# A change to a kernel

A Trainium2 kernel in Tile. Each change is traced through the code before it is run; then its result is given, and at the end why.

## The inputs

From the reference program:

~~~python
D_MODEL = 1024
BATCH = 1
SEQ = 4096
DEPTH = 1
D_MIX = D_MODEL
D_POOL = D_MIX // 4
POOL_WINDOWS = (2, 4, 8, 16)
N_POOL_GROUPS = len(POOL_WINDOWS)
POOL_GROUP = D_POOL // N_POOL_GROUPS
D_RWKV = D_MIX - D_POOL
HEAD_SIZE = 64
N_RWKV_HEADS = D_RWKV // HEAD_SIZE
D_DECAY_LORA = 64
D_AAA_LORA = 64
D_GATE_LORA = 128
D_RWKV_IN = 3 * D_RWKV + D_DECAY_LORA + D_AAA_LORA + D_GATE_LORA
D_IN = D_POOL + D_RWKV_IN
N_GROUPS = 4
EXPERTS_PER_GROUP = 8
N_EXPERTS = N_GROUPS * EXPERTS_PER_GROUP
TOP_K = 2
D_EXPERT = D_MODEL // 4
ROW_BLOCK = 128
LN_EPS = 1e-5
LNX_EPS = 64e-5
DEEPNORM_ALPHA = (2.0 * DEPTH) ** 0.25
DEEPNORM_BETA = (8.0 * DEPTH) ** -0.25
kernel_name = "hybrid_pool_rwkv7_hiermoe_deepnorm"
_drawn_inputs = setup_inputs
def setup_inputs(seed: int = 0) -> dict:
    key = jax.random.key(seed)
    ks = jax.random.split(key, 28)
    nrm = lambda k, shape, scale: jax.random.normal(k, shape, jnp.float32) * scale
    L = DEPTH
    return {
        "x": nrm(ks[0], (BATCH, SEQ, D_MODEL), 1.0),
        "w_in": nrm(ks[1], (L, D_MODEL, D_IN), D_MODEL ** -0.5),
        "pool_w": nrm(ks[2], (L, N_POOL_GROUPS, POOL_GROUP, POOL_GROUP), POOL_GROUP ** -0.5),
        "pool_scale": 1.0 + nrm(ks[3], (L, D_POOL), 0.1),
        "mu_shift": jax.random.uniform(ks[4], (L, D_RWKV_IN), jnp.float32),
        "w0": jnp.linspace(-6.0, -1.0, D_RWKV, dtype=jnp.float32)[None, :] + nrm(ks[5], (L, D_RWKV), 0.1),
        "w_up": nrm(ks[6], (L, D_DECAY_LORA, D_RWKV), 0.1),
        "a0": nrm(ks[7], (L, D_RWKV), 0.1),
        "a_up": nrm(ks[8], (L, D_AAA_LORA, D_RWKV), 0.1),
        "g_up": nrm(ks[9], (L, D_GATE_LORA, D_RWKV), D_GATE_LORA ** -0.5),
        "k_k": 0.85 + nrm(ks[10], (L, D_RWKV), 0.05),
        "k_a": 1.0 + nrm(ks[11], (L, D_RWKV), 0.05),
        "r_k": nrm(ks[12], (L, N_RWKV_HEADS, HEAD_SIZE), 0.1),
        "lnx_g": 1.0 + nrm(ks[13], (L, D_RWKV), 0.1),
        "lnx_b": nrm(ks[14], (L, D_RWKV), 0.01),
        "w_out": nrm(ks[15], (L, D_MIX, D_MODEL), D_MIX ** -0.5 * DEEPNORM_BETA),
        "ln1_g": 1.0 + nrm(ks[16], (L, D_MODEL), 0.05),
        "ln1_b": nrm(ks[17], (L, D_MODEL), 0.01),
        "router_group": nrm(ks[18], (L, D_MODEL, N_GROUPS), D_MODEL ** -0.5),
        "router_group_b": nrm(ks[19], (L, N_GROUPS), 0.01),
        "router_expert": nrm(ks[20], (L, D_MODEL, N_EXPERTS), D_MODEL ** -0.5),
        "router_expert_b": nrm(ks[21], (L, N_EXPERTS), 0.01),
        "exp_gate": nrm(ks[22], (L, N_EXPERTS, D_MODEL, D_EXPERT), D_MODEL ** -0.5),
        "exp_up": nrm(ks[23], (L, N_EXPERTS, D_MODEL, D_EXPERT), D_MODEL ** -0.5),
        "exp_down": nrm(ks[24], (L, N_EXPERTS, D_EXPERT, D_MODEL), D_EXPERT ** -0.5 * DEEPNORM_BETA),
        "ln2_g": 1.0 + nrm(ks[25], (L, D_MODEL), 0.05),
        "ln2_b": nrm(ks[26], (L, D_MODEL), 0.01),
    }
def setup_inputs(seed=0):
    import zlib
    import numpy as np
    out = dict(_drawn_inputs(seed))
    spreads = {}
    factors = {'w_up': 3.054,
     'a0': 4.183,
     'k_k': 20.528,
     'k_a': 3.122,
     'lnx_b': 8.0,
     'ln1_b': 3.724,
     'router_group_b': 21.635,
     'router_expert_b': 25.343,
     'ln2_b': 5.611}
    for name, (base, spread) in spreads.items():
        noise = np.random.default_rng([zlib.crc32(name.encode()), seed]).standard_normal(out[name].shape)
        drawn = base * np.exp(spread * noise) if base else spread * noise
        out[name] = __import__('jax').numpy.asarray(drawn.astype(out[name].dtype))
    for name, factor in factors.items():
        out[name] = (out[name] * factor).astype(out[name].dtype)
    return out
~~~

## The kernel

This version passes the check below. Parts that the changes do not touch are left out, as marked.

~~~python
import math
from contextlib import ExitStack
import concourse.bass as bass
from concourse import mybir
F32 = mybir.dt.float32
F32R = mybir.dt.float32r
I32 = mybir.dt.int32
AF = mybir.ActivationFunctionType
OP = mybir.AluOpType
PSUM = bass.MemoryType.PSUM
D = 1024
S = 4096
KD = D // 128
NPAIR = 6
SEG = 512
# ... lines 16 to 21 left out
def phase_project(tc, A, rkv, lora, mixT):
# ... lines 23 to 28 left out
    with ExitStack() as ctx:
        cst = ctx.enter_context(tc.tile_pool(name="pj_c", bufs=1))
        wst = ctx.enter_context(tc.tile_pool(name="pj_w", bufs=2))
        xp = ctx.enter_context(tc.tile_pool(name="pj_x", bufs=3))
        xtp = ctx.enter_context(tc.tile_pool(name="pj_xt", bufs=2))
        zp = ctx.enter_context(tc.tile_pool(name="pj_z", bufs=3))
        pacc = ctx.enter_context(tc.tile_pool(name="pj_acc", bufs=4, space=PSUM))
        ptr = ctx.enter_context(tc.tile_pool(name="pj_tr", bufs=3, space=PSUM))
        ident = cst.tile([128, 128], F32, name="pj_id")
        identity(nc, ident)
# ... lines 39 to 60 left out
        H = 16
# ... lines 62 to 69 left out
        wpool = ctx.enter_context(tc.tile_pool(name="pj_wr", bufs=1))
        for g in range(2):
# ... lines 72 to 74 left out
            def load_x(t):
                hi = xtp.tile([128, KD, SEG], F32R, name="xhi")
                lo = xtp.tile([128, KD, SEG], F32R, name="xlo")
                for q in range(QS):
                    xq = xp.tile([128, D], F32, name="xq")
                    nc.sync.dma_start(xq, x[t * SEG + q * 128:t * SEG + (q + 1) * 128, :])
                    qs = slice(q * 128, (q + 1) * 128)
                    for k0 in range(0, KD, 4):
                        pt = ptr.tile([128, 4, 128], F32, name="pt")
                        for k in range(4):
                            nc.tensor.transpose(pt[:, k, :], xq[:, (k0 + k) * 128:(k0 + k + 1) * 128], ident)
                        nc.scalar.activation(hi[:, k0:k0 + 4, qs], pt, AF.Copy)
                        nc.vector.tensor_tensor(lo[:, k0:k0 + 4, qs], pt, hi[:, k0:k0 + 4, qs].bitcast(F32),
                                                op=OP.subtract)
                xts[t] = (hi, lo)
            load_x(0)
            whi, wlo = [], []
            for i, (kind, c0, ix) in enumerate(ct):
# ... lines 93 to 100 left out
            for t in range(NT):
                if t + 1 < NT:
                    load_x(t + 1)
                xhi, xlo = xts.pop(t)
                later = {}
                for i, (kind, c0, ix) in enumerate(ct):
                    if i in later:
                        later.pop(i)()
# ... lines 109 to 113 left out
                    tok = slice(t * SEG, (t + 1) * SEG)
                    if kind == "p":
                        zb = zp.tile([128, H + SEG], F32, name="pzb", bufs=1)
                        nc.gpsimd.tensor_copy(zb[:, :H], pcar[:, ix, :])
                        nc.scalar.activation(zb[:, H:], ps, AF.Copy)
                        nc.gpsimd.tensor_copy(pcar[:, ix, :], zb[:, SEG:])
                        W = H + SEG
                        a = zp.tile([128, W], F32, name="pa", bufs=1)
                        b = zp.tile([128, W], F32, name="pb", bufs=1)
                        nc.vector.tensor_tensor(a[:, 1:], zb[:, 1:], zb[:, :W - 1], op=OP.add)
                        if ix == 0:
                            nc.vector.tensor_tensor(b[64:, 3:], a[64:, 3:], a[64:, 1:W - 2], op=OP.add)
                            nc.vector.tensor_copy(b[:64, 3:], a[:64, 3:])
                        else:
                            nc.vector.tensor_tensor(b[:, 3:], a[:, 3:], a[:, 1:W - 2], op=OP.add)
                            nc.vector.tensor_tensor(a[:, 7:], b[:, 7:], b[:, 3:W - 4], op=OP.add)
                            nc.vector.tensor_tensor(b[64:, 15:], a[64:, 15:], a[64:, 7:W - 8], op=OP.add)
# ... lines 131 to 138 left out
                        def mix(ix=ix, m=m, tok=tok):
                            pp = pacc.tile([128, SEG], F32, name="acc")
                            nc.tensor.matmul(pp, lhsT=pw[:, ix, :], rhs=m, start=True, stop=True)
                            po = zp.tile([128, SEG], F32, name="po", bufs=1)
                            nc.scalar.activation(po, pp, AF.Copy, scale=psc[:, ix:ix + 1])
                            nc.sync.dma_start(mixT[ix * 128:(ix + 1) * 128, tok], po)
# ... lines 145 to 148 left out
                    nc.scalar.activation(zm[:, 1:], ps, AF.Copy, scale=muc[:, ix:ix + 1])
# ... lines 150 to 156 left out
                        nc.scalar.activation(zo[:64], zo[:64], AF.Tanh)
                    else:
                        nc.scalar.activation(zo, zo, AF.Tanh, scale=0.5)
                        nc.vector.tensor_scalar(zo, zo, 0.5, 0.5, op0=OP.mult, op1=OP.add)
                    zh = zp.tile([128, 2, SEG], F32R, name="zh", bufs=1)
                    nc.scalar.activation(zh[:, 0, :], zo, AF.Copy)
                    nc.vector.tensor_tensor(zh[:, 1, :], zo, zh[:, 0, :].bitcast(F32), op=OP.subtract)
                    nc.sync.dma_start(lora[ix - 18][:, :, tok], zh.bitcast(F32))
TT = 256
NC = TT // 64
# ... lines 167 to 187 stand in the diff
        def load(n):
            t, g = divmod(n, 2)
            u = units[n] = {}
            tok = slice(t * TT, (t + 1) * TT)
            def get(j):
                x = u["rkv"[j]] = (un if j == 2 else ld).tile([128, 3, TT], F32, name="ld_" + "rkv"[j])
                nc.sync.dma_start(x, rkv[j][:, 3 * g:3 * g + 3, tok])
            get(0)
            get(1)
            if g == 0:
# ... lines 198 to 206 left out
        lo, up = slice(0, 64), slice(64, 128)
        rc, ac = (lo, up), (up, lo)
        def split(name, src):
# ... lines 210 to 215 left out
            nc.scalar.activation(h, w, AF.Copy)
            nc.vector.tensor_tensor(l, w, h.bitcast(F32), op=OP.subtract)
            if n == 64:
                nc.vector.memset(l[64:].bitcast(F32), 0.0)
            return h, l
        brief = ctx.enter_context(ExitStack())
        stg = brief.enter_context(tc.tile_pool(name="rw_w", bufs=1))
        first = load(0)
        for _ in first:
            pass
# ... lines 226 to 232 stand in the diff
        nc.vector.memset(ones2, 0.0)
        nc.vector.memset(avg, 0.0)
        for h, hs in enumerate((lo, up)):
            nc.vector.memset(ones[hs, hs], 1.0)
            nc.vector.memset(ones2[hs, h:h + 1], 1.0)
            nc.vector.memset(avg[hs, hs], 1.0 / 64)
        nc.vector.tensor_tensor(cen, ident, avg, op=OP.subtract)
        masks = []
        for j in range(2):
            mask = cst.tile([128, 128], F32, name=f"mask{j}")
            nc.gpsimd.memset(mask, 1.0)
            for hs in (lo, up):
                for cs, b in ((ac[j], -1), (rc[j], 0)):
                    nc.gpsimd.affine_select(out=mask[hs, cs], in_=mask[hs, cs], compare_op=OP.is_ge, fill=0.0, base=b,
                                            pattern=[[1, 64]], channel_multiplier=-1)
            masks.append(mask)
        smask = cst.tile([128, NC, 64], F32, name="smask")
# ... lines 250 to 263 left out
        rows = stg.tile([len(vecs) * NPAIR, 128], F32, name="rows")
        for i, m in enumerate(vecs):
            ap = A[m] if len(A[m].shape) == 2 else A[m].rearrange("l h d -> l (h d)")
            nc.sync.dma_start(rows[i * NPAIR:(i + 1) * NPAIR], ap.rearrange("l (c p) -> (l c) p", p=128))
        ps = ptr.tile([128, len(vecs), NPAIR], F32, name="tr")
        nc.tensor.transpose(ps.rearrange("p a b -> p (a b)"), rows, ident[:len(vecs) * NPAIR, :len(vecs) * NPAIR])
# ... lines 270 to 272 left out
        ka1 = cst.tile([128, NPAIR], F32, name="ka1")
        for x in (hw0, ha0, ka2):
            nc.vector.tensor_scalar(x, x, 0.5, None, op0=OP.mult)
        nc.vector.tensor_scalar(ka1, ka2, -1.0, 1.0, op0=OP.mult, op1=OP.add)
        P65 = cst.tile([128, CP, 65], F32, name="p65")
        nc.vector.memset(P65[:, :, 0:1], 1.0)
        def zeroed(name, shape, n):
            out = []
            for i in range(n):
                t = cst.tile(shape, F32, name=f"{name}{i}")
# ... lines 283 to 291 stand in the diff
        ch = ctx.enter_context(tc.tile_pool(name="rw_h", bufs=2))
        po = ctx.enter_context(tc.tile_pool(name="rw_o", bufs=1))
        def gate(t):
            lor[t][2] = ld.tile([128, 2, TT], F32R, name="lgt")
            nc.sync.dma_start(lor[t][2].bitcast(F32), lora[1][:, :, t * TT:(t + 1) * TT])
            yield
        flat = lambda x: x.rearrange("p a b -> p (a b)")
        ck = lambda x: flat(x).rearrange("p (c t) -> p c t", t=64)
        half = lambda x, j: x.rearrange("p (q j) t -> p q j t", j=2)[:, :, j]
        trio = lambda dt=F32: ptr.tile([128, 3, 128], dt, name="tr")
        duo = lambda: ptr.tile([128, 2, TT], F32, name="tr")
        def prep(n):
            t, g = divmod(n, 2)
            u = units[n]
            r, k = u["r"], u["k"]
            lw, la, _ = lor[t]
            thw = pr.tile([128, 3, TT], F32, name="thw")
            tha = pr.tile([128, 3, TT], F32, name="tha")
            kx = pr.tile([128, 3, TT], F32, name="kx")
            sq = pr.tile([128, 3, TT], F32, name="sq")
            for p in range(3):
                q = 3 * g + p
                qs = slice(q * 128, q * 128 + 128)
                ps = duo()
                for i, (w, x) in enumerate(((wup, lw), (aup, la))):
# ... lines 317 to 319 left out
                nc.scalar.activation(tha[:, p, :], ps[:, 1, :], AF.Tanh, bias=ha0[:, q:q + 1], scale=0.5)
                yield
            nc.scalar.activation(thw, thw, AF.Copy, bias=1.0)
            yield
            for p in range(3):
                q = 3 * g + p
                nc.scalar.activation(kx[:, p, :], k[:, p, :], AF.Copy, scale=kkc[:, q:q + 1])
            yield
            nc.scalar.activation(sq, kx, AF.Square)
            yield
            for p in range(3):
                nc.vector.tensor_tensor_scan(thw[:, p, :], flat(smask), thw[:, p, :], 0.0, op0=OP.mult, op1=OP.add)
            yield
            rt = po.tile([128, 3, TT], F32, name="ysq")[:2]
# ... lines 334 to 340 stand in the diff
            yield
            rn = pr.tile([96, 32], F32, name="rn", bufs=2)
            for f in range(2):
# ... lines 344 to 352 stand in the diff
            pc = u["pc"] = un.tile([128, CP], F32, name="pc", bufs=4)
            nc.scalar.activation(pc, P65[:, :, 64], AF.Copy)
            yield
            nc.scalar.activation(pin, ck(thw), AF.Exp, scale=CDEC)
            yield
            k2 = u["k2"] = thw
            for p in range(3):
                q = 3 * g + p
                nc.scalar.activation(k2[:, p, :], tha[:, p, :], AF.Identity, bias=ka1[:, q:q + 1], scale=ka2[:, q:q + 1])
            yield
            AR = u["AR"] = un.tile([128, CP, 128], F32, name="ar")
            for j in range(2):
                nc.vector.tensor_tensor(half(AR, j)[:, :, rc[j]], half(ck(r), j), half(P65, j)[:, :, 1:], op=OP.mult)
                yield
            for j in range(2):
                nc.vector.tensor_tensor(half(AR, j)[:, :, ac[j]], half(ck(kx), j), half(P65, j)[:, :, :64], op=OP.mult)
                yield
            nc.vector.scalar_tensor_tensor(tha, tha, 1.0, kx, op0=OP.add, op1=OP.mult)
            yield
# ... lines 372 to 394 stand in the diff
            g = n % 2
            u = units[n]
            r, v, k2 = u["r"], u["v"], u["k2"]
            for p in range(3):
                q = 3 * g + p
                nc.vector.scalar_tensor_tensor(k2[:, p, :], r[:, p, :], rkc[:, q:q + 1], k2[:, p, :],
                                               op0=OP.mult, op1=OP.mult)
            yield
            bv = u["bv"] = un.tile([128, 3, TT], F32, name="bv", bufs=4)
            for p0, m in ((0, 2), (2, 1)):
                ps = duo()
                for p in range(m):
                    nc.tensor.matmul(ps[:, p, :], lhsT=ones, rhs=k2[:, p0 + p, :], start=True, stop=True)
                nc.vector.tensor_tensor(bv[:, p0:p0 + m, :], ps[:, :m, :], v[:, p0:p0 + m, :], op=OP.mult)
                yield
        def invert(n, rn):
            e = nc.gpsimd
            G = pr.tile([96, 32, 32], F32, name="gi")
            for f in range(2):
                for b in range(2):
                    o = slice(b * 32, b * 32 + 32)
                    q = f * 48 + b * 24
                    nc.sync.dma_start(G[q:q + 24], gsc[n].rearrange("h i s t -> (h i) s t")[:, o, o])
            Dh = units[n]["D"] = pr.tile([96, 16, 32], F32, name="db", bufs=2)
            e.tensor_tensor(Dh, eye, rn.unsqueeze(1).to_broadcast([96, 16, 32]), op=OP.mult)
            e.tensor_tensor(G, G, rn.unsqueeze(1).to_broadcast([96, 32, 32]), op=OP.mult)
            tmp = pr.tile([96, 256], F32, name="tmp")
            for x in range(31):
                a, b = x // 2 + 1, 31 - x
                tm = tmp[:, :a * b].rearrange("p (a b) -> p a b", b=b)
                e.tensor_tensor(tm, Dh[:, :a, x:x + 1].to_broadcast([96, a, b]),
                                G[:, x, x + 1:].unsqueeze(1).to_broadcast([96, a, b]), op=OP.mult)
# ... lines 427 to 545 stand in the diff
            nc.scalar.activation(ysq, Y, AF.Square)
            yield
            nc.vector.tensor_reduce(ss, ysq, axis=mybir.AxisListType.X, op=OP.add)
            yield
            va = po.tile([128, NH], F32, name="va")
            yi = po.tile([128, NH], I32, name="yi")
            ra = po.tile([128, NH], F32, name="ra")
            tm = po.tile([128, NH], F32, name="tm")
            nc.vector.tensor_scalar(va, ss, 1.0 / 64, 64e-5, op0=OP.mult, op1=OP.add)
            nc.vector.tensor_scalar(yi, va.bitcast(I32), 1, None, op0=OP.arith_shift_right)
            nc.vector.tensor_scalar(ra.bitcast(I32), yi, -1.0, float(0x5f3759df), op0=OP.mult, op1=OP.add)
            yield
            for _ in range(3):
# ... lines 559 to 563 left out
            nc.vector.tensor_tensor(Y, Y, ra.unsqueeze(2).to_broadcast([128, NH, 64]), op=OP.mult)
            yield
            yT = po.tile([128, 3, TT], F32, name="yT")
            for p in range(3):
                q = 3 * g + p
                ps = ptr.tile([128, TT], F32, name="tr")
                for c in range(NC // 2):
                    nc.tensor.transpose(ps[:, c * 128:c * 128 + 128], flat(Y[:, 6 * c + 2 * p:6 * c + 2 * p + 2, :]), ident)
# ... lines 572 to 575 left out
            for p0, m in ((0, 2), (2, 1)):
                ps = duo()
                for p in range(m):
                    q = 3 * g + p0 + p
                    for i, (a, b) in enumerate(((0, 0), (0, 1), (1, 0))):
                        nc.tensor.matmul(ps[:, p, :], lhsT=gup[a][:, q * 128:q * 128 + 128], rhs=lor[t][2][:, b, :],
                                         start=i == 0, stop=i == 2)
                nc.vector.tensor_tensor(yT[:, p0:p0 + m, :], yT[:, p0:p0 + m, :], ps[:, :m, :], op=OP.mult)
                if p0:
                    nc.sync.dma_start(mixT[256 + 384 * g:256 + 384 * g + 384, t * TT:(t + 1) * TT]
                                      .rearrange("(a p) t -> p a t", p=128), yT)
                    units.pop(n)
                yield
        pieces = []
# ... lines 590 to 602 stand in the diff
            if n % 2 == 0:
                put(gate(n // 2), ST * (n + 1), GATE)
            put(prep(n), ST * (n - 2), PREP)
            put(bonus(n), ST * (n - 2), BONUS)
# ... lines 607 to 614 stand in the diff
NG = 4
EG = 8
CAP = 4096
PAD = 128
BPE = CAP // 128
LAG = 1
BATCHES = [4] * 7 + [3, 1]
GIVEN = [4] * 2 + [3] * 14 + [2] * 16
def bcast_row(ap, n):
    return bass.AP(tensor=ap.tensor, offset=ap.offset, ap=[[0, 128], [1, n]])
def phase_out(tc, A, mixT, hrow, acc, tab, firstd, pland):
    nc = tc.nc
    x = A["x"].rearrange("b s d -> (b s) d")
    with ExitStack() as ctx:
        wop = ctx.enter_context(tc.tile_pool(name="o_wo", bufs=1))
        cst = ctx.enter_context(tc.tile_pool(name="o_c", bufs=1))
        wst = ctx.enter_context(tc.tile_pool(name="o_w", bufs=2))
        mp = ctx.enter_context(tc.tile_pool(name="o_m", bufs=3))
        hp = ctx.enter_context(tc.tile_pool(name="o_h", bufs=3))
        sm = ctx.enter_context(tc.tile_pool(name="o_s", bufs=2))
        pacc = ctx.enter_context(tc.tile_pool(name="o_pa", bufs=4, space=PSUM))
        ptr = ctx.enter_context(tc.tile_pool(name="o_pt", bufs=2, space=PSUM))
        prt = ctx.enter_context(tc.tile_pool(name="o_pr", bufs=2, space=PSUM))
# ... lines 638 to 640 left out
        def load(q):
# ... lines 642 to 646 left out
            nc.scalar.activation(mh, m, AF.Copy)
# ... lines 648 to 654 left out
        for k in range(KD):
# ... lines 656 to 659 left out
            nc.scalar.activation(h, ws, AF.Copy)
# ... lines 661 to 663 left out
        ident = cst.tile([128, 128], F32, name="o_id")
        identity(nc, ident)
        before = cst.tile([128, 128], F32, name="before")
# ... lines 667 to 683 left out
        ii = cst.tile([128, NE], I32, name="ii")
        nc.gpsimd.iota(ii, pattern=[[1, NE]], base=0, channel_multiplier=0)
        iof = cst.tile([128, NE], F32, name="iof")
        nc.vector.tensor_copy(iof, ii)
# ... lines 688 to 703 left out
        def first(QB, eq, pos, n):
            t = sm.tile([128, QB, n], F32, name=f"first{n}")
            nc.vector.tensor_tensor(t, eq, iom[:, EG - n:].unsqueeze(1).to_broadcast([128, QB, n]), op=OP.mult)
            nc.vector.tensor_reduce(pos, t, axis=mybir.AxisListType.X, op=OP.min)
            nc.vector.tensor_scalar(pos, pos, float(n), None, op0=OP.add)
        def onehot(QB, out, pos, n):
            nc.vector.tensor_tensor(out, iof[:, :n].unsqueeze(1).to_broadcast([128, QB, n]),
                                    pos.unsqueeze(2).to_broadcast([128, QB, n]), op=OP.is_equal)
# ... lines 712 to 731 left out
        def plan():
# ... lines 733 to 735 left out
            sq = [128, NE, NE]
            nc.vector.tensor_tensor(gt, key.unsqueeze(1).to_broadcast(sq), key.unsqueeze(2).to_broadcast(sq), op=OP.is_gt)
# ... lines 738 to 782 left out
        def route(q0, QB, L):
            q1 = lambda t: t.unsqueeze(2)
# ... lines 785 to 789 left out
            gmb = q1(gm).to_broadcast([128, QB, NG])
# ... lines 791 to 800 left out
            nc.vector.tensor_tensor(el, L[:, :, NG:].rearrange("p q (g e) -> p q g e", e=EG),
                                    G1.unsqueeze(3).to_broadcast([128, QB, NG, EG]), op=OP.mult)
# ... lines 803 to 805 left out
            for s in range(2):
# ... lines 807 to 809 left out
                nc.vector.tensor_tensor(eq, es, q1(m).to_broadcast([128, QB, EG]), op=OP.is_equal)
# ... lines 811 to 819 left out
            W = sm.tile([128, QB, 2], F32, name="W")
# ... lines 821 to 825 left out
            nc.vector.reciprocal(W[:, :, 0], den)
            nc.vector.tensor_tensor(W[:, :, 1], W[:, :, 0], d, op=OP.mult)
            E = [sm.tile([128, QB, NE], F32, name=f"E{s}") for s in range(2)]
            for s in range(2):
                nc.vector.tensor_tensor(E[s].rearrange("p q (g e) -> p q g e", e=EG),
                                        G1.unsqueeze(3).to_broadcast([128, QB, NG, EG]),
                                        O[s].unsqueeze(2).to_broadcast([128, QB, NG, EG]), op=OP.mult)
            both = sm.tile([128, QB, NE], F32, name="both")
# ... lines 834 to 844 left out
            row = sm.tile([128, 2, QB, 2], I32, name="row")
            for s in range(2):
# ... lines 847 to 853 left out
                for q in range(QB):
                    nc.gpsimd.iota(row[:, s, q, 0:1], pattern=[[0, 1]], base=(q0 + q) * 128, channel_multiplier=1)
                nc.vector.tensor_copy(row[:, s, :, 1].bitcast(F32), W[:, :, s])
                for q in range(QB):
                    st = nc.gpsimd.indirect_dma_start(
                        out=tab, out_offset=bass.IndirectOffsetOnAxis(ap=ids[:, s, q, :], axis=0),
                        in_=row[:, s, q, :], in_offset=None)
                    for other in scat:
                        tc.declare_no_dep(st.ins, other.ins, reason="another place of the table")
                    scat.append(st)
            if q0 + QB == NQ - BATCHES[-1]:
# ... lines 865 to 867 left out
        def product(q, n):
            mh, ml, xt, h = state[q]
            ns = slice(n * 512, n * 512 + 512)
            ps = pacc.tile([128, 512], F32, name="o_ps")
            for k in range(KD):
                for i, (a, w) in enumerate(((mh, wh), (ml, wh), (mh, wl))):
# ... lines 874 to 876 left out
        def norm(q):
# ... lines 878 to 882 left out
            nc.scalar.activation(ah, h, AF.Copy, scale=ALPHA)
            nc.sync.dma_start(acc[t0:t0 + 128, :], ah)
        def turn(q):
            h = state[q][3]
            hT = hp.tile([128, KD, 128], F32, name="hT")
            for k0 in range(0, KD, 4):
                pt = ptr.tile([128, 4, 128], F32, name="o_pt")
                for k in range(4):
                    nc.tensor.transpose(pt[:, k, :], h[:, (k0 + k) * 128:(k0 + k + 1) * 128], ident)
                nc.scalar.activation(hT[:, k0:k0 + 4, :], pt, AF.Copy)
            state[q] = hT
        def logits(q):
            hT = state.pop(q)
            if q in begin:
                state["L"] = q, begin[q], sm.tile([128, begin[q], NG + NE], F32, name="L")
            q0, QB, L = state["L"]
# ... lines 899 to 901 left out
            nc.vector.tensor_tensor(L[:, q - q0, :], pl, br, op=OP.add)
            if q == q0 + QB - 1:
                state["route"] = route(q0, QB, L)
                next(state["route"])
        begin = {sum(BATCHES[:i]): n for i, n in enumerate(BATCHES)}
        for q in range(NQ + LAG + 1):
# ... lines 908 to 916 left out
            if 0 <= q - LAG - 1 < NQ:
                if q - LAG - 1 in begin and q > LAG + 1:
                    next(state["route"])
                logits(q - LAG - 1)
        next(state["route"])
        tc.no_sync_barrier()
        plan()
def ln_rows(nc, sm, h, leps, g, b):
    st = sm.tile([128, 2, 6], F32, name="ln_st")
    for n in range(2):
        nc.vector.bn_stats(st[:, n, :], h[:, n * 512:n * 512 + 512])
    mv = sm.tile([128, 2], F32, name="ln_mv")
    nc.vector.bn_aggr(mv, st)
    rs = sm.tile([128, 1], F32, name="ln_rs")
    nc.scalar.activation(rs, mv[:, 1:2], AF.Ln, bias=leps)
    nc.scalar.activation(rs, rs, AF.Exp, scale=-0.5)
    nc.vector.scalar_tensor_tensor(h, h, mv[:, 0:1], g, op0=OP.subtract, op1=OP.mult)
    nc.vector.scalar_tensor_tensor(h, h, rs, b, op0=OP.mult, op1=OP.add)
DE = 256
NF = DE // 128
def phase_moe(tc, A, hrow, acc, tab, firstd, pland):
# ... lines 938 to 944 left out
    with ExitStack() as ctx:
        cst = ctx.enter_context(tc.tile_pool(name="m_c", bufs=1))
        wst = ctx.enter_context(tc.tile_pool(name="m_ws", bufs=4))
        wsp = [ctx.enter_context(tc.tile_pool(name=f"m_w{i}", bufs=1)) for i in range(2)]
        xp = ctx.enter_context(tc.tile_pool(name="m_x", bufs=2))
        hp = ctx.enter_context(tc.tile_pool(name="m_h", bufs=2))
        pg = ctx.enter_context(tc.tile_pool(name="m_pg", bufs=3, space=PSUM))
        py = ctx.enter_context(tc.tile_pool(name="m_py", bufs=3, space=PSUM))
        ptr = ctx.enter_context(tc.tile_pool(name="m_pt", bufs=2, space=PSUM))
        ident = cst.tile([128, 128], F32, name="m_id")
        identity(nc, ident)
# ... lines 956 to 959 left out
        one = lambda ap: ap.rearrange("e p k f -> (e p) k f")
        shape = {"g": [128, KD, DE], "u": [128, KD, DE], "d": [128, NF, D]}
        def fetch(r, behind=()):
# ... lines 963 to 969 left out
            eng2.dma_start(ix[:, :GIVEN[r]], one(te[ds2, :, :GIVEN[r], :]))
            hi, lo = {}, {}
            for n, src in (("g", wg), ("u", wu), ("d", wd)):
                hi[n] = wsp[r % 2].tile(shape[n], F32R, name="wh_" + n)
                lo[n] = wsp[r % 2].tile(shape[n], F32R, name="wl_" + n)
                half = shape[n][1] // 2
                for s in (slice(0, half), slice(half, 2 * half)):
                    w = wst.tile([128, half, shape[n][2]], F32, name="ws")
                    eng.dma_start(w, one(src[ds, :, s, :]))
                    with ExitStack() as es:
                        for ins in behind:
                            es.enter_context(tc.issue_after(ins))
                        nc.scalar.activation(hi[n][:, s], w, AF.Copy)
                        nc.vector.tensor_tensor(lo[n][:, s], w, hi[n][:, s].bitcast(F32), op=OP.subtract)
            return ix, hi, lo
# ... lines 985 to 992 left out
        def turn(xg, store):
            for k0 in range(0, KD, 4):
                pt = ptr.tile([128, 4, 128], F32, name="m_pt")
                for k in range(4):
                    nc.tensor.transpose(pt[:, k, :], xg[:, (k0 + k) * 128:(k0 + k + 1) * 128], ident)
                store(slice(k0, k0 + 4), pt)
        last = []
        def rows(r, ix):
            xh = xp.tile([128, KD, KM * 128], F32R, name="xh", bufs=1)
            xl = xp.tile([128, KD, KM * 128], F32R, name="xl", bufs=1)
            for b in range(GIVEN[r]):
                bs = slice(b * 128, (b + 1) * 128)
                def store(ks, pt):
                    last[:] = [nc.scalar.activation(xh[:, ks, bs], pt, AF.Copy).ins,
                               nc.vector.tensor_tensor(xl[:, ks, bs], pt, xh[:, ks, bs].bitcast(F32),
                                                       op=OP.subtract).ins]
                turn(gather(ix[:, b]), store)
            return xh, xl
        def hidden(r, hi, lo, xh, xl):
            N = 128 * GIVEN[r]
            out = []
            for f in range(NF):
                fs = slice(f * 128, (f + 1) * 128)
                ps = []
                for n in "gu":
                    p = pg.tile([128, 512], F32, name="p_gu")
                    for k in range(KD):
                        for i, (a, c) in enumerate(((hi[n], xh), (hi[n], xl), (lo[n], xh))):
# ... lines 1021 to 1028 left out
                nc.scalar.activation(a[:, :N], sg[:, :N], AF.Copy)
# ... lines 1030 to 1032 left out
        def weigh(ps, ix):
            y = hp.tile([128, D], F32, name="y")
            for n, p in enumerate(ps):
                nc.scalar.activation(y[:, n * 512:n * 512 + 512], p, AF.Copy, scale=ix[:, 1:2].bitcast(F32))
            scatter(ix, y)
        def down(r, ix, hi, lo, hid):
            ps = {}
            def part(j, f):
                b, n = divmod(j, 2)
# ... lines 1042 to 1044 left out
                for i, (x, w) in enumerate(((a, hi), (c, hi), (a, lo))):
# ... lines 1046 to 1057 left out
        x = rows(0, cur[0])
        for r in range(NE):
            ix, hi, lo = cur
            if r + 1 < NE:
                cur = fetch(r + 1, list(last))
            hid = hidden(r, hi, lo, *x)
            if r + 1 < NE:
                x = rows(r + 1, cur[0])
            down(r, ix, hi, lo, hid)
        n = nc.values_load(orow[0:1, 0, 2:3], min_val=0, max_val=128)
        with tc.For_i(0, n) as i:
# ... lines 1069 to 1073 left out
            for m, src in (("g", wg), ("u", wu), ("d", wd)):
                w[m] = wsp[0].tile(shape[m], F32R, name="wh_" + m).bitcast(F32)
                eng.dma_start(w[m], one(src[bass.ds(er, 1)]))
            xT = xp.tile([128, KD, KM * 128], F32R, name="xh", bufs=1).bitcast(F32)
            turn(gather(ix), lambda ks, pt: nc.scalar.activation(xT[:, ks, :128], pt, AF.Copy))
            hid = hp.tile([128, KM * 128], F32, name="sg")
            for f in range(NF):
                fs = slice(f * 128, (f + 1) * 128)
# ... lines 1082 to 1099 left out
def phase_final(tc, A, acc, out):
    nc = tc.nc
    o = out.rearrange("b s d -> (b s) d")
    with ExitStack() as ctx:
        cst = ctx.enter_context(tc.tile_pool(name="f_c", bufs=1))
        hp = ctx.enter_context(tc.tile_pool(name="f_h", bufs=24))
        sm = ctx.enter_context(tc.tile_pool(name="f_s", bufs=3))
# ... lines 1107 to 1113 left out
        for n in GROUPS:
            st = sm.tile([128, n, 2, 6], F32, name="f_st")
            mv = sm.tile([128, n, 2], F32, name="f_mv")
            rs = sm.tile([128, n], F32, name="f_rs")
            mr = sm.tile([128, n], F32, name="f_mr")
            hs = []
            for i in range(n):
                h = hp.tile([128, D], F32, name="f_h")
                nc.sync.dma_start(h, acc[(t + i) * 128:(t + i + 1) * 128, :])
                for c in range(2):
                    nc.vector.bn_stats(st[:, i, c, :], h[:, c * 512:c * 512 + 512])
                nc.vector.bn_aggr(mv[:, i, :], st[:, i])
                hs.append(h)
            nc.scalar.activation(rs, mv[:, :, 1], AF.Ln, bias=leps)
            nc.scalar.activation(rs, rs, AF.Exp, scale=-0.5)
            nc.vector.scalar_tensor_tensor(mr, mv[:, :, 0], -1.0, rs, op0=OP.mult, op1=OP.mult)
            for i, h in enumerate(hs):
                nc.scalar.activation(h, h, AF.Identity, bias=mr[:, i:i + 1], scale=rs[:, i:i + 1])
# ... lines 1132 to 1135 left out
def body(tc, A, out):
    with tc.tile_pool(name="dram", bufs=1, space=bass.MemoryType.DRAM) as dp:
# ... lines 1138 to 1140 left out
        gsc = dp.tile([NU, 2, CP, 64, 64], F32, name="d_gsc")
        dsc = dp.tile([NU, 2 * 2 * CP, 32, 32], F32, name="d_dsc")
# ... lines 1143 to 1149 left out
        phase_rwkv(tc, A, rkv, lora, mixT, gsc, dsc, rsc)
# ... lines 1151 to 1173 left out
~~~

## The check

Each version is built for the chip and then run in the instruction-level simulator with its race detector on. The run must end, and the outputs must be finite and agree with the reference within bounds. A version can fail by a data race, a semaphore race, a deadlock, NaN or inf, wrong values, a read of memory that it has not written, or a refusal by the build. The simulator fills memory that was never written with NaN and refuses most reads of bytes that still belong to an earlier tile. Tile gives a tile its slot at its first write; tiles of one tag take their slots in the order in which the code first writes them, while other ready work may be reordered; a deadlock over slots is found when the kernel is built. The race detector takes semaphore waits and drains, with what follows from them, as order. Queue order serves between TensorE's matmuls and transposes, except in the row-tile case below; on another engine it does not order a compute instruction's write after an earlier compute instruction's read, whatever the distance. It also counts as data races, when nothing orders them, two engines on one PSUM bank and 32-partition quadrant, reads included; two matmuls from different row tiles of one tiling mode into one bank and quadrant; and two Pool instructions in which different Q7 cores both read or both write the same 16 partitions, the cores being counted from each operand's start partition. A wait on an engine's compute instruction covers its earlier compute instructions. Most reads of SBUF or PSUM bytes last written under another tensor's name are refused, padding included.

## Change 1, to the kernel above

~~~diff
--- before.py
+++ after.py
@@ -167,21 +167,22 @@
 NU = 2 * (S // TT)
 CP = 3 * NC
 ST = 24 * NC
-LOAD = [12.75, 81.25]
-GATE = [-59.5]
-PREP = [-71.75, -71.0, -70.25, -68.0, -66.5, -66.5, -56.75, -55.25, -55.25, -55.25, -46.25, -31.0, -21.0, -21.0, -21.0, -8.75, -8.75, -8.75, -6.0, 1.25, 1.25, 1.25, 1.25, 20.25, 21.0, 21.0, 21.0, 21.0, 21.0, 21.0, 21.25, 30.75]
-BONUS = [6.0, 22.75, 23.25]
-MERGE = [40.75, 87.0, 106.75, 106.75, 117.5, 117.5]
-POST = [28.75, 35.0, 35.0, 37.25, 57.75, 76.0, 86.0, 113.25, 113.25, 115.5, 118.25, 152.5, 155.75]
-AHEAD = [4.5, 9.0]
-CHUNK = [11.5, 26.25, 30.5, 31.75, 40.25]
+LOAD = [2, 81]
+GATE = [-59]
+PREP = [-71, -70, -69, -66, -64, -60, -57, -54, -53, -52, -45, -44, -40, -36, -23, -21, -18, -15, -12, -10, -6, -4, -2, -1, 0, 4, 12, 28, 36, 38]
+BONUS = [2, 18, 19]
+MERGE = [52, 70, 74, 74, 84, 84]
+POST = [4, 12, 13, 20, 24, 28, 36, 49, 50, 51, 60, 66, 67]
+TAIL = [-4]
+VALUES = [-27]
+CHUNK = [0, 8, 16]
 def phase_rwkv(tc, A, rkv, lora, mixT, gsc, dsc, rsc):
     nc = tc.nc
     with ExitStack() as ctx:
         cst = ctx.enter_context(tc.tile_pool(name="rw_c", bufs=1))
         ld = ctx.enter_context(tc.tile_pool(name="rw_l", bufs=2))
         un = ctx.enter_context(tc.tile_pool(name="rw_u", bufs=3))
-        ptr = ctx.enter_context(tc.tile_pool(name="rw_pt", bufs=4, space=PSUM))
+        ptr = ctx.enter_context(tc.tile_pool(name="rw_pt", bufs=3, space=PSUM))
         pch = ctx.enter_context(tc.tile_pool(name="rw_pc", bufs=1, space=PSUM))
         units = {}
         lor = {}
@@ -226,7 +227,7 @@
         ident = cst.tile([128, 128], F32, name="rw_id")
         identity(nc, ident)
         ones = cst.tile([128, 128], F32, name="ones")
-        ones2 = cst.tile([128, 2], F32, name="ones2")
+        ones2 = cst.tile([128, 128], F32, name="ones2")
         cen = cst.tile([128, 128], F32, name="cen")
         avg = cst.tile([128, 128], F32, name="avg")
         nc.vector.memset(ones, 0.0)
@@ -283,9 +284,9 @@
                 (nc.gpsimd if len(out) % 2 else nc.vector).memset(t, 0.0)
                 out.append(t)
             return out
-        Us = zeroed("ut", [128, 2, CP, 64], 2)
-        RSs = [cst.tile([128, 6, 64], F32, name=f"rs{i}") for i in range(3)]
-        Ss = [zeroed(f"st{g_}", [128, 3, 128], 2) for g_ in range(2)]
+        Us = zeroed("ut", [128, 2, CP // 2, 64], 2)
+        RSs = [cst.tile([128, 2, 2, 3, 64], F32, name=f"rs{i}") for i in range(3)]
+        Ss = [zeroed(f"st{g_}", [128, 3, 64], 2) for g_ in range(2)]
         brief.close()
         ctx.enter_context(tc.manual_schedule())
         pr = ctx.enter_context(tc.tile_pool(name="rw_p", bufs=1))
@@ -334,7 +335,7 @@
             for p0, m in ((0, 2), (2, 1)):
                 ps = duo()
                 for p in range(m):
-                    nc.tensor.matmul(ps[:2, p, :], lhsT=ones2, rhs=sq[:, p0 + p, :], start=True, stop=True)
+                    nc.tensor.matmul(ps[:, p, :], lhsT=ones2, rhs=sq[:, p0 + p, :], start=True, stop=True)
                 nc.scalar.activation(rt[:, p0:p0 + m, :], ps[:2, :m, :], AF.Copy)
                 yield
             nc.sync.dma_start(rsc[n], rt)
@@ -344,9 +345,6 @@
                 for b in range(2):
                     q = f * 48 + b * 24
                     nc.sync.dma_start(rn[q:q + 24], rsc[n].rearrange("h p (c b x) -> b (h p c) x", b=2, x=32)[b])
-            yield
-            nc.vector.tensor_scalar(rn, rn, 1e-24, None, op0=OP.max)
-            nc.vector.reciprocal(rn, rn)
             yield
             pin = ck(sq)
             nc.scalar.activation(P65[:, :, 1:], ck(thw), AF.Exp, scale=-CDEC)
@@ -372,23 +370,29 @@
             nc.vector.tensor_tensor(k2, k2, k, op=OP.mult)
             yield
             KB = u["KB"] = un.tile([128, CP, 128], F32, name="kb")
-            nc.vector.tensor_tensor(KB[:, :, lo], ck(k2), pin, op=OP.mult)
-            yield
-            nc.vector.scalar_tensor_tensor(KB[:, :, up], ck(tha), -0.5, pin, op0=OP.mult, op1=OP.mult)
+            for j in range(2):
+                nc.vector.tensor_tensor(half(KB, j)[:, :, rc[j]], half(ck(k2), j), half(pin, j), op=OP.mult)
+                yield
+            for j in range(2):
+                nc.vector.tensor_tensor(half(KB, j)[:, :, ac[j]], half(ck(tha), j), half(pin, j), op=OP.mult)
+                yield
+            nc.vector.tensor_scalar(rn, rn, 1e-24, -2.0, op0=OP.max, op1=OP.mult)
+            nc.vector.reciprocal(rn, rn)
             yield
             G = u["G"] = un.tile([128, 2, CP, 128], F32, name="g")
             for c in range(NC):
-                for h, hs in enumerate((lo, up)):
-                    ps = trio()
-                    for p in range(3):
-                        i = p * NC + c
-                        nc.tensor.matmul(ps[:, p, :], lhsT=KB[hs, i, :], rhs=AR[hs, i, :], start=True, stop=True)
-                    nc.vector.tensor_tensor(G[:, h, c::NC, :], ps, masks[c % 2].unsqueeze(1).to_broadcast([128, 3, 128]),
-                                            op=OP.mult)
-                    yield
+                ps = [trio(), trio()]
+                for p in range(3):
+                    i = p * NC + c
+                    for h, hs in enumerate((lo, up)):
+                        nc.tensor.matmul(ps[h][:, p, :], lhsT=KB[hs, i, :], rhs=AR[hs, i, :], start=True, stop=True)
+                for h in range(2):
+                    nc.vector.tensor_tensor(G[:, h, c::NC, :], ps[h],
+                                            masks[c % 2].unsqueeze(1).to_broadcast([128, 3, 128]), op=OP.mult)
+                yield
             gd = gsc[n].rearrange("h (q j) s t -> j s (h q) t", j=2)
             for j in range(2):
-                nc.sync.dma_start(gd[j], G[up].rearrange("p h (q j) t -> p j (h q) t", j=2)[:, j, :, ac[j]])
+                nc.sync.dma_start(gd[j], G[ac[j]].rearrange("p h (q j) t -> p j (h q) t", j=2)[:, j, :, ac[j]])
             invert(n, rn)
             yield
         def bonus(n):
@@ -427,119 +431,124 @@
                 e.tensor_tensor(Dh[:, :a, x + 1:], Dh[:, :a, x + 1:], tm, op=OP.add)
         def merge(n):
             u = units[n]
-            U = Us[n % 2]
+            U = u["U"] = Us[n % 2]
             Dh = u["D"]
             for f in range(2):
                 nc.sync.dma_start(dsc[n, :, f::2, :], Dh[f * 48:f * 48 + 48])
             Uf = U.rearrange("p h i y -> p (h i) y")
-            dv = dsc[n].rearrange("(b q) x y -> b x q y", b=2)
-            for b in range(2):
-                q = 64 + 32 * b
-                nc.sync.dma_start(Uf[q:q + 32, :, 32 * b:32 * b + 32], dv[b])
-            yield
-            W = ch.tile([128, 2, CP, 32], F32, name="w", bufs=1)
-            nc.vector.transpose(W[64:96], U[64:96, :, :, :32])
-            yield
-            ps = ptr.tile([128, CP, 32], F32, name="tr")
-            for i in range(CP):
-                if i == CP // 2:
-                    yield
-                a = ac[i % 2].start
-                for h in range(2):
-                    nc.tensor.matmul(ps[64 * h + 32:64 * h + 64, i, :], lhsT=u["G"][64:96, h, i, a + 32:a + 64],
-                                     rhs=W[64:96, h, i, :], start=True, stop=True)
-            for h in range(2):
-                nc.scalar.activation(W[96:, h], ps[64 * h + 32:64 * h + 64], AF.Copy)
-            yield
-            ps = ptr.tile([128, CP, 32], F32, name="tr")
-            for i in range(CP):
-                if i == CP // 2:
-                    yield
-                for h in range(2):
-                    nc.tensor.matmul(ps[64 * h:64 * h + 32, i, :], lhsT=W[96:, h, i, :], rhs=U[96:, h, i, 32:],
-                                     start=True, stop=True)
-            for h in range(2):
-                nc.vector.tensor_copy(U[64:96, h, :, 32:], ps[64 * h:64 * h + 32])
-            u["U"] = U
-            yield
+            dv = dsc[n].rearrange("(b q j) x y -> b j x q y", b=2, j=2)
+            for j in range(2):
+                for b in range(2):
+                    q = ac[j].start + 32 * b
+                    nc.sync.dma_start(Uf[q:q + 32, :, 32 * b:32 * b + 32], dv[b, j])
+            yield
+            W = ch.tile([128, CP, 32], F32, name="w", bufs=1)
+            nc.vector.transpose(W[:96], Uf[:96, :, :32])
+            yield
+            G = u["G"].rearrange("p h (q j) t -> p j (h q) t", j=2)
+            quarter = [(slice(a.start, a.start + 32), slice(a.start + 32, a.start + 64)) for a in ac]
+            for s in range(2):
+                ps = [ptr.tile([128, CP, 32], F32, name="tr") for _ in range(2)]
+                for q in range(CP):
+                    if q == CP // 2:
+                        yield
+                    for j in range(2):
+                        q0, q1 = quarter[j]
+                        if s == 0:
+                            nc.tensor.matmul(ps[j][q1, q, :], lhsT=G[q0, j, q, q1], rhs=W[q0, q, :],
+                                             start=True, stop=True)
+                        else:
+                            nc.tensor.matmul(ps[j][q0, q, :], lhsT=W[q1, q, :], rhs=Uf[q1, q, 32:],
+                                             start=True, stop=True)
+                for j in range(2):
+                    q0, q1 = quarter[j]
+                    if s == 0:
+                        nc.scalar.activation(W[q1], ps[j][q1], AF.Copy)
+                    else:
+                        nc.vector.tensor_copy(Uf[q0, :, 32:], ps[j][q0])
+                yield
         NM = NU * NC
-        PH = [(p, h) for p in range(3) for h in range(2)]
+        HP = [(h, p) for p in range(3) for h in range(2)]
         ops = {m: {} for m in range(NM + 2)}
         cur = [0, 0]
-        def ahead(m):
+        PA = pch.tile([128, 2, 512], F32, name="pza")
+        PR = pch.tile([128, 2, 512], F32, name="pzr")
+        three = lambda x: x.rearrange("p h (a i) -> p h a i", i=64)
+        pza, pzu, pzr = three(PA[:, :, :192]), three(PA[:, :, 192:384]), three(PR[:, :, :192])
+        def tail(m):
             n, c = divmod(m, NC)
             u = units[n]
-            o = ops[m]
-            ii = [p * NC + c for p in range(3)]
-            T = o["T"] = ch.tile([128, 3, 128], F32, name="kbT")
+            T = ops[m]["T"] = ch.tile([128, 3, 128], F32, name="kbT")
             ps = trio()
             for p in range(3):
-                nc.tensor.transpose(ps[:, p, :], u["KB"][:, ii[p], :], ident)
+                nc.tensor.transpose(ps[:, p, :], u["KB"][:, p * NC + c, :], ident)
             nc.scalar.activation(T, ps, AF.Copy)
             yield
-            pz = o["pz"] = pch.tile([128, 6, 64], F32, name="pz", bufs=2)
-            for q, (p, h) in enumerate(PH):
-                for cs in ((ac[c % 2], rc[c % 2]) if q == 0 else (ac[c % 2],)):
-                    nc.tensor.matmul(pz[cs, q, :], lhsT=u["G"][lo, h, ii[p], cs], rhs=o["R"][lo, q, :],
-                                     start=q == 0, stop=False, skip_group_check=True)
-            yield
-        def values(m):
+        def values(k):
+            n, c = divmod(2 * k, NC)
+            v = units[n]["v"]
+            R = RSs[k % 3]
+            ps = trio()
+            for p in range(3):
+                nc.tensor.matmul(ps[:, p, :], lhsT=v[:, p, c * 64:c * 64 + 128], rhs=cen, start=True, stop=True)
+            for j in range(2):
+                ops[2 * k + j]["R"] = R[:, j]
+                nc.scalar.activation(R[rc[j], j], ps[rc[j]].rearrange("p a (h i) -> p h a i", i=64), AF.Copy)
+            yield
+        def fromk(m, q):
+            if m >= NM:
+                return
             n, c = divmod(m, NC)
-            v = units[n]["v"]
-            R = ops[m]["R"] = RSs[m % 3]
-            ps = trio()
-            def one(p):
-                nc.tensor.matmul(ps[lo, p, :], lhsT=v[:, p, c * 64:c * 64 + 64], rhs=cen, start=True, stop=True)
-            def store():
-                nc.scalar.activation(R[lo], ps[lo].rearrange("p a (h i) -> p (a h) i", i=64), AF.Copy)
-            return one, store
+            h, p = HP[q]
+            j = c % 2
+            nc.tensor.matmul(pza[ac[j], h, p, :], lhsT=units[n]["G"][rc[j], h, p * NC + c, ac[j]],
+                             rhs=ops[m]["R"][rc[j], h, p, :], start=q < 2, stop=False, skip_group_check=True)
         def chunk(m):
             n, c = divmod(m, NC)
             g, j = n % 2, c % 2
             u = units[n]
-            o = ops.pop(m)
-            ii = [p * NC + c for p in range(3)]
-            pz, R, G = o["pz"], o["R"], u["G"]
+            o = ops[m]
+            R, G, AR = o["R"], u["G"], u["AR"]
             St = Ss[g][cur[g]]
             Sn = Ss[g][1 - cur[g]]
             cur[g] = 1 - cur[g]
-            for p in range(3):
-                nc.tensor.matmul(pz[:, 2 * p:2 * p + 2, :], lhsT=u["AR"][:, ii[p], :], rhs=St[:, p, :], start=False,
-                                 stop=False, skip_group_check=True)
-            Z = ch.tile([128, 6, 64], F32, name="z")
-            nc.scalar.activation(Z[up], pz[ac[j]], AF.Copy)
-            yield
-            pa = pch.tile([128, 6, 64], F32, name="pa")
-            one, store = values(m + 2) if m + 2 < NM else (lambda p: None, lambda: None)
-            for q, (p, h) in enumerate(PH):
-                nc.tensor.matmul(pa[up, q, :], lhsT=u["U"][up, h, ii[p], :], rhs=Z[up, q, :], start=True, stop=True)
-                if h:
-                    one(p)
-            nc.scalar.activation(R[up], pa[up], AF.Copy)
-            yield
-            store()
+            hs = (lo, up)
+            for h, p in HP:
+                h = 1 - h
+                nc.tensor.matmul(pza[ac[j], h, p, :], lhsT=AR[hs[h], p * NC + c, ac[j]], rhs=St[hs[h], p, :],
+                                 start=False, stop=True, skip_group_check=True)
+            Z = ch.tile([128, 2, 3, 64], F32, name="z")
+            nc.scalar.activation(Z[ac[j]], pza[ac[j]], AF.Copy)
+            for h, p in HP:
+                h = 1 - h
+                nc.tensor.matmul(pzr[rc[j], h, p, :], lhsT=AR[hs[h], p * NC + c, rc[j]], rhs=St[hs[h], p, :],
+                                 start=p == 0, stop=False, skip_group_check=True)
+            yield
+            for q, (h, p) in enumerate(HP):
+                nc.tensor.matmul(pzu[ac[j], h, p, :], lhsT=u["U"][ac[j], h, p * (NC // 2) + c // 2, :],
+                                 rhs=Z[ac[j], h, p, :], start=True, stop=True, skip_group_check=True)
+                fromk(m + 1, q)
+            nc.scalar.activation(R[ac[j]], pzu[ac[j]], AF.Copy)
             yield
             pn = pch.tile([128, 3, 64], F32, name="pn")
-            for q, (p, h) in enumerate(PH):
-                hs = slice(64 * h, 64 * h + 64)
-                nc.tensor.matmul(pn[hs, p, :], lhsT=o["T"][:, p, hs], rhs=R[:, q, :], start=True, stop=True)
+            for h, p in HP:
+                nc.tensor.matmul(pn[hs[h], p, :], lhsT=o["T"][:, p, hs[h]], rhs=R[:, h, p, :], start=True, stop=True)
             pcb = u["pc"][:, c::NC].unsqueeze(2).to_broadcast([128, 3, 64])
-            for hs in (lo, up):
-                nc.vector.tensor_tensor(Sn[hs, :, hs], pn[hs], St[hs, :, hs], op=OP.add)
-                nc.vector.tensor_tensor(Sn[hs, :, hs], Sn[hs, :, hs], pcb[hs], op=OP.mult)
-            yield
-            for q, (p, h) in enumerate(PH):
-                rows = slice(0 if q else 64, 128)
-                nc.tensor.matmul(pz[rc[j], q, :], lhsT=G[rows, h, ii[p], rc[j]], rhs=R[rows, q, :], start=False,
-                                 stop=q == 5, skip_group_check=True)
+            nc.vector.tensor_tensor(Sn, pn, St, op=OP.add)
+            nc.vector.tensor_tensor(Sn, Sn, pcb, op=OP.mult)
+            for h, p in HP:
+                nc.tensor.matmul(pzr[rc[j], h, p, :], lhsT=G[:, h, p * NC + c, rc[j]], rhs=R[:, h, p, :],
+                                 start=False, stop=True, skip_group_check=True)
             if c == 0:
-                u["Y"] = po.tile([128, NC // 2, 6, 64], F32, name="y", bufs=2)
-            nc.scalar.activation(u["Y"][rc[j], c // 2], pz[rc[j]], AF.Copy)
+                u["Y"] = po.tile([128, NC // 2, 3, 2, 64], F32, name="y", bufs=2)
+            if j:
+                nc.scalar.activation(u["Y"][:, c // 2].rearrange("p a h i -> p h a i"), pzr, AF.Copy)
+            ops.pop(m)
             yield
         def post(n):
             t, g = divmod(n, 2)
             u = units[n]
-            Y = u["Y"].rearrange("p c a i -> p (c a) i")
+            Y = u["Y"].rearrange("p c a h i -> p (c a h) i")
             NH = NC * 3
             ysq = po.tile([128, 3, TT], F32, name="ysq").rearrange("p a (b i) -> p (a b) i", i=64)
             ss = po.tile([128, NH], F32, name="ss")
@@ -590,13 +599,11 @@
         def put(gen, base, places):
             pieces.extend((base + x, gen) for x in places)
         def begin():
-            for m in range(2):
-                one, store = values(m)
-                for p in range(3):
-                    one(p)
-                store()
-            yield
-        put(begin(), 0, [-1])
+            next(values(0))
+            for q in range(6):
+                fromk(0, q)
+            yield
+        put(begin(), 0, [-5])
         for n in range(NU):
             if n:
                 put(load(n), ST * (n - 3), LOAD)
@@ -607,8 +614,10 @@
             put(merge(n), ST * (n - 1), MERGE)
             put(post(n), ST * (n + 1), POST)
             for m in range(n * NC, n * NC + NC):
-                put(ahead(m), ST // NC * m, AHEAD if m else [-0.5, -0.5])
+                put(tail(m), ST // NC * m, TAIL)
                 put(chunk(m), ST // NC * m, CHUNK)
+                if m % 2 == 0 and m:
+                    put(values(m // 2), ST // NC * m, VALUES)
         for _, gen in sorted(pieces, key=lambda x: x[0]):
             next(gen)
 NE = 32
~~~

### Trace

1. The hunks, in order.
- Placement lists: new LOAD, GATE, PREP (30 entries), BONUS, MERGE, POST, TAIL, VALUES, CHUNK.
- `rw_pt` goes from 4 to 3 PSUM slots of tag "tr".
- `ones2` becomes [128,128].
- `Us` [128,2,6,64], `RSs` [128,2,2,3,64], `Ss` [128,3,64].
- The norm matmul writes all 128 partitions of `ps`.
- The `rn` max/reciprocal moves later and takes a factor -2.
- KB halves alternate by chunk parity; G uses two `trio()` tiles at once; `gd` reads `G[ac[j]]`.
- `merge` works per parity j; `PA`, `PR` are 2-bank PSUM tiles; `tail`, `values`, `fromk`, `chunk` are rewritten.
- `Y` is viewed as (c a h).
- `begin` and the `put` calls change.

2. Yields against places. `prep` printed yields: 3 (p loop) + 4 + 2 (rt) + 1 (rsc) + 1 (rn loads) + 4 (P65, pc, pin, k2) + 4 (AR) + 2 (tha, k2) + 4 (KB) + 1 (rn) + 4 (G) + 1 = 31. The same count on the old code gives 33 against a PREP of 32, so one yield is counted twice. It is the `yield` after `P65`: the diff ends at the Exp line, and whether a yield follows is not printed. Without it the old count is 32 and the new is 30, matching both lists. `merge`: 1+1+2×2 = 6. `chunk`: 3. `tail`, `values`: 1 each.

3. PSUM banks. "tr" is at most 2 KiB (`duo`), 3 banks; `PA` 2, `PR` 2, `pn` 1. Total 8 of 8. Two live "tr" tiles in `merge` cross a yield: places 74 and 74, 84 and 84, offset 96(n-1). Equal places can be split only by pieces of the same key; chunk keys are 24m+{0,8,16}, tail 24m-4, values 24m-27, PREP offsets modulo 96 include -12 (84) but not -22 (74). At 84, sorting is stable and `prep(n+2)` is put after `merge(n)`, so the two merge pieces stay adjacent. Three slots suffice.

4. Norm matmul. `ones2` is fully memset to 0, columns 0 and 1 set per half; `ps[:2]` is read as before. Closed by `nc.vector.memset(ones2, 0.0)`.

5. Scale. Old: KB's a-part carried -0.5, `rn` = 1/ss. New: KB carries `tha` alone, `rn` = -0.5/ss. `invert` scales G (built from KB's a-part and AR) and `Dh` by `rn`: G·rn is unchanged. `Dh` gains -0.5, so U and R's a-rows gain -0.5, and they meet KB-derived operands (`T`, G a-rows) that lost it. The product holds. In `merge`, the off-diagonal block is D·G·D: factors (-0.5)²·(-2) = -0.5, consistent with the diagonal.

6. Operand partitions. `half(KB, j)` pairs use full 128-partition inputs. G's partitions follow KB columns: k-rows at rc[j], a-rows at ac[j]; columns r at rc[j], a at ac[j]. Is the mask still right? It is built for both `hs` with the same column patterns, independent of row meaning. `gd[j]` reads `G[ac[j]]` columns ac[j]: the a–a block.

7. G matmuls. h=0 uses rows 0:64, h=1 rows 64:128: different row tiles, written into `ps[0]` and `ps[1]`, separate banks.

8. `merge` indices. The writes `dsc[n, :, f::2, :]` and `Dh[f*48:...]` need a `dsc` shape and `eye` from lines left out; `G[q:q+24]` orders rows (b, h, i), i = 2q'+j, so `(b q j)` with q = (h q') of 12 matches `Uf`'s (h i) of 2×6. j=0: ac = up, rows 64:96 and 96:128; j=1: rows 0:32 and 32:64. `transpose(W[:96], Uf[:96,:,:32])` reads rows 32:64 columns :32, written by the `zeroed` memset under the same name and never overwritten. s=0: j=0 row tile 64 into `ps[0][96:128]`, j=1 row tile 0 into `ps[1][32:64]`; each bank sees one row tile. s=1 likewise on fresh tiles. `W[32:64]` is overwritten and `W[96:]` first written before s=1 reads them. `U` index p·2 + c//2 = (4p+c)//2 matches q'.

9. Bank `PA`, row tiles. Bank h, chunk j=0, output partitions 64:128. `fromk` uses rows rc[0] = lo into both banks. Then the AR matmuls: order h=1 (rows up, bank 1), h=0 (rows lo, bank 0). Bank 1, quadrants 2–3 thus receives a row-lo matmul (`fromk`, h=1) and then a row-up matmul (AR, h=1), both 64×64 tiles. What orders them? `fromk(m)` is issued in `chunk(m-1)`'s second piece. After it, `R[ac] ← pzu` on ScalarE reads banks written by pzu matmuls; `fromk(m,5)` (h=1, p=2) is issued after the last pzu matmul, so that wait need not cover it. But the AR matmul reads `St` = `Sn` from VectorE, which waited on the `pn` matmuls, later on TensorE than `fromk(m,5)`; a wait covers earlier instructions. This holds within a unit; when g switches (c=0), `St` is older. There the AR matmul still writes `PA` bank after ScalarE's read of `pzu`, a same-bank pair of two engines that Tile serializes, but that read waited only up to pzu q=5 unless the same bank tracking made it wait on `fromk(m,5)`, issued earlier in program order into bank 1 of the same tensor. It does: the read follows `fromk` in code and touches both banks. Closed. For m=0, `fromk(0)` in `begin` at -5 has no ScalarE read of `PA` between it and the AR matmuls of `chunk(0)` at 0. Between them: `tail(0)` at -4, transposes and a ScalarE copy, and PREP pieces at -4, -2, -1 of unit 2 (KB multiplies on VectorE, no matmul). The AR matmul (h=1, rows up) reads `AR` of unit 0 and the zeroed `St`, long finished. No wait on TensorE lies between `fromk(0,1)` (rows lo, bank 1, partitions 64:128) and it, unless a TensorE instruction in between waits on something later than `fromk`. The `tail` transposes wait for a "tr" slot released by earlier readers, `values(0)`'s copies at most, which precede `fromk`. The two writes are unordered: a race.

10. Steady state. pzu (rows ac[j], partitions ac[j]) interleaves with `fromk(m+1)` (rows rc[j'] = ac[j], partitions ac[j'] = rc[j]): same row tile, other quadrants. pzu follows AR of row lo in bank 0 through the `Z` copy. `start=True` on pzu clears only quadrants ac[j], where pza is finished. `PR`: AR rows hs[h] into bank h, later 128-row G matmuls, another tiling mode and after the `R` wait.

11. Values. `values(k)` at 48k-27 precedes `fromk(2k)` at 24(2k-1)+8 = 48k-16. `R[:, j]` rows rc[j] and ac[j] are both written before `pn`. `v` loads at 96(n-3)+81, early enough. `Y` is copied at j=1 once both halves of `pzr` are written.

12. Weighing. Values, banks and steady state close. The one opening is m=0: `fromk(0, q)` h=1 from row tile lo and the `AR[up]` matmul into bank 1, quadrants 2–3, with queue order only. The Trainium skill, PSUM — Partial Sum Buffer, states that different row tiles need software synchronization on one bank. An incidental wait inserted by the builder could cover it; the printed lines show none. The forecast is a data race.

Verdict before the run: it fails with a data race (chance of passing: 35 in 100).

### Result

The version failed with a data race.

~~~text
PsumBankConflict: PSUM bank conflict (core 0): PE WRITE(pza_7389) and the earlier PE WRITE(pza_7389) both use PSUM bank 4, partitions 64-95, and nothing orders them: the earlier instruction is PE instruction #4909 and engine PE is only synchronized with PE instructions through #4903. PSUM collision: two Tensor Engine matmuls from different row tiles (stationary operands at SBUF partitions 0 and 64, tiling mode 64x64) write the same PSUM bank quadrant (partitions 64-127 and 64-127) without ordering. The PE array runs different row tiles of one tiling mode concurrently; on trn2 this is NRT error 1004 (PSUM_COLLISION) at 4 or more fp32 columns per matmul and silently wrong sums at 1-2 columns.
Prior Instruction I-7933 :  PE Matmult out=[dt.float32@pza_7389_set+66176:[[1024, 64], [1, 64]]] in=[dt.float32@rs0_7366_set+320:[[768, 64], [1, 64]], dt.float32@g_7466_set+2624:[[3072, 64], [1, 64]]] start_tensor_calc=False stop_tensor_calc=False tile_size=(64, 64) tile_position=(0, 64) 
Current Instruction I-7943 :  PE Matmult out=[dt.float32@pza_7389_set+66048:[[1024, 64], [1, 64]]] in=[dt.float32@st00_7369_set+12288:[[192, 64], [1, 64]], dt.float32@ar_7445_set+98368:[[1536, 64], [1, 64]]] start_tensor_calc=False stop_tensor_calc=True tile_size=(64, 64) tile_position=(64, 64) 
~~~

## Trying a fix

Step 9: the prior matmul, `rs0` +320 and `g` +2624 into `pza` +66176, is `fromk(0, 5)` (h=1, p=2, rows 0-63); the current one, `st00` with `ar` +98368, opens `chunk(0)` on rows 64-127. Nothing in `begin` supplies the wait past #4903.

~~~diff
--- before.py
+++ after.py
@@ -603,4 +603,5 @@
             for q in range(6):
                 fromk(0, q)
+            nc.scalar.activation(ops[0]["R"][up], pza[up], AF.Copy)
             yield
         put(begin(), 0, [-5])
~~~

The added ScalarE copy waits for `fromk(0, 5)` and reads both banks; the first AR matmuls must wait for that read before writing `pza`. All copied words are written, and `chunk(0)` overwrites the copied R rows before use. No space is added. The remaining risk is the unit switch, where order rests on the `R` copy waiting for `fromk(m + 1, 5)` in the same bank but other partitions, or wrong values. Chance of passing: 77 in 100.

The patched version passed the check.

The run confirms that a ScalarE read between the prologue and the first state matmuls orders them; it also passed the unit switch, which the patch left alone. The patched version was not run on a chip. The patch cures the fault. It costs one otherwise useless copy and gives up any overlap of the first state matmuls with `begin`. No other printed place shows the same gap.

## Why change 1 failed

The deciding rule comes from the message and the Trainium skill, PSUM — Partial Sum Buffer, which agree: different row tiles of one tiling mode that write one bank quadrant need software synchronization. Before the change, the state matmul took `lhsT=u["AR"][:, ii[p], :]`, all 128 rows, so it was no second row tile of the same tiling mode beside the `lo` matmuls of `ahead`.

On a chip such an overlap gives error 1004.

The trace in hindsight. Step 9 decided it by treating m=0 apart. It named `fromk(0,1)`; the message's offsets give `fromk(0, 5)`, same bank and row tile. The doubt in step 12 about an incidental wait is settled: synchronization ends at #4903.

Step 2, "= 31" and "whether a yield follows is not printed": `pc = u["pc"]` directly follows the `P65` Exp line with no yield, so the count is 30. Step 8, "need a `dsc` shape … from lines left out": it is printed, `[NU, 2 * 2 * CP, 32, 32]`.

Steps 5 and 8 (`eye`) and 11 (the `v` load place) rested on left-out lines; step 9's closing of the g switch rested on Tile's bank tracking, and the patched version passed with it.

To carry over. When a pipeline prologue issues matmuls that the steady state issues inside the previous chunk, check the first chunk separately. Two matmuls from different row tiles of one tiling mode that write one PSUM bank quadrant need a wait chain or an explicit drain between them, and the cross-engine read that supplies the wait on later trips may not exist on the first.
